# A change to a kernel

A Trainium2 kernel in raw Bass. Each change is traced through the code before it is run; then its result is given, and at the end why.

## The inputs

From the reference program:

~~~python
D_MODEL = 1024
BATCH = 1
SEQ = 256
DEPTH = 2
HEAD_DIM = 64
N_HEADS = D_MODEL // HEAD_DIM
MIX_WIDTH = N_HEADS * HEAD_DIM
N_MIXERS = 3
Q_BLOCK = 128
ROPE_THETA = 10000.0
EPS = 1e-6
NEG_INF = -1e30
BIG = 1e30
SCALE = HEAD_DIM ** -0.5
NSA_KV_HEADS = 4
NSA_CMP_LEN = 32
NSA_CMP_STRIDE = 16
NSA_SLC_LEN = 64
NSA_TOPK = 16
NSA_WINDOW = 512
NSA_Q_BLOCK = 64
A_IN = MIX_WIDTH + 6 * NSA_KV_HEADS * HEAD_DIM + 3 * N_HEADS + MIX_WIDTH
SWA_KV_HEADS = 2
SWA_WINDOW = 128
B_IN = MIX_WIDTH + 2 * SWA_KV_HEADS * HEAD_DIM + MIX_WIDTH
C_IN = 3 * MIX_WIDTH + N_HEADS + MIX_WIDTH
DEPTH_2 = 1
CHUNK = 64
N_META = 16
QBLK = 128
SB_HEADS = 8
SB_HEAD_DIM = D_MODEL // SB_HEADS
DF_HEADS = 8
DF_HEAD_DIM = D_MODEL // (2 * DF_HEADS)
SB_W = SB_HEADS * SB_HEAD_DIM
DF_QK_W = DF_HEADS * 2 * DF_HEAD_DIM
DF_V_W = DF_HEADS * 2 * DF_HEAD_DIM
IN_W = 3 * SB_W + 2 * DF_QK_W + DF_V_W
D_FF = -(-(8 * D_MODEL) // (3 * 256)) * 256
_drawn_inputs = setup_inputs
def setup_inputs(seed=0):
    out = dict(first_inputs(seed))
    for name, value in second_inputs(seed + 1).items():
        if name != "x":
            out[name + "_2"] = value
    return out
def setup_inputs(seed=0):
    import zlib
    import numpy as np
    out = dict(_drawn_inputs(seed))
    spreads = {}
    factors = {'norm_gains': 6.056,
     'a_q_gain': 8.0,
     'a_k_gain': 8.0,
     'a_cmp_pos': 3.177,
     'b_q_gain': 8.0,
     'b_k_gain': 8.0,
     'b_sinks': 64.0,
     'b_gate_2': 22.488,
     'lam_q1_2': 24.248,
     'subln_g_2': 71.064,
     'meta_2': 8.0,
     'norm_mix_g_2': 8.0,
     'w_gate_2': 4.451,
     'lam_k1_2': 7.657,
     'lam_q2_2': 8.0,
     'lam_k2_2': 8.0,
     'w_br_sb_2': 5.866,
     'norm_ffn_g_2': 8.0,
     'w_ffn_gate_2': 3.647,
     'w_ffn_up_2': 3.422,
     'w_ffn_down_2': 3.42}
    for name, (base, spread) in spreads.items():
        noise = np.random.default_rng([zlib.crc32(name.encode()), seed]).standard_normal(out[name].shape)
        drawn = base * np.exp(spread * noise) if base else spread * noise
        out[name] = jnp.asarray(drawn.astype(out[name].dtype))
    for name, factor in factors.items():
        out[name] = (out[name] * factor).astype(out[name].dtype)
    return out
~~~

## The kernel

This version passes the check below. Parts that the changes do not touch are left out, as marked.

~~~python
from contextlib import ExitStack
import numpy as np
import concourse.bass as bass
from concourse import mybir
F = mybir.dt.float32
R = mybir.dt.float32r
B16 = mybir.dt.bfloat16
I32 = mybir.dt.int32
ACT = mybir.ActivationFunctionType
ALU = mybir.AluOpType
X = mybir.AxisListType.X
P = 128
# ... lines 13 to 66 left out
        for half in range(2):
# ... lines 68 to 70 left out
        for half in range(2):
# ... lines 72 to 118 left out
def program(nc, io, out):
    chunks, first, NSUB = weight_plan(io)
    sub_of = []
    for n, (view, a, b, subs, how, s0) in enumerate(chunks):
        for j in range(subs):
            sub_of.append((n, j))
    with ExitStack() as ctx:
# ... lines 126 to 139 left out
        tmp = sb("tmp", [P, 1792])
# ... lines 141 to 149 left out
        ps = [pairs[i // 2][:, i % 2, :] for i in range(8)]
        S = {}
        for name in (
            "raw0 raw1 raw2 raw_first ones gain_ps pos_row pos_ps ld_cst ld_stage ld_gb ld_rows ld_pos ld_misc ld_w1 ld_w2 ld_meta ld_fin stored "
            "ld_x0 ld_x1 o_ps hi_ready lo_ready sub_used dve act pool "
            "staged conv gcol_ps gcol_sb "
# ... lines 156 to 169 left out
        tri = crr[:, 0:P]
        blk = crr[:, G_BLK - G_TRI:G_BLK - G_TRI + P]
        ones_neg = crr[:, G_ONE - G_TRI:G_ONE - G_TRI + P]
        minus_ones = crr[:, G_ONE - G_TRI:G_ONE - G_TRI + MP].bitcast(F)
        dist = crr[:, G_DIST - G_TRI:G_DIST - G_TRI + 448]
        qr = ar[:, 0:2048].rearrange("p (t n) -> p t n", t=2)
        zs = ar[:, 2048:4096].rearrange("p (a n) -> p a n", a=8)
        kd = [ar[:, 4096 + 1024 * i:5120 + 1024 * i].rearrange("p (t g u d) -> p t g u d", t=2, g=4, u=2) for i in range(4)]
        kT = [ar[:, 8192 + 1280 * i:9472 + 1280 * i].rearrange("p (g n) -> p g n", g=5) for i in range(2)]
        kT_pos = ar[:, 8192:10752].rearrange("p (k n) -> p k n", k=2)[:, :, 1024:1280]
        vv = [ar[:, 12288 + 512 * i:12800 + 512 * i].rearrange("p (t n) -> p t n", t=2) for i in range(2)]
        tabs = ar[:, 13312:14848].rearrange("p (i f t d) -> p i f t d", i=6, f=2, t=2)
        og = ar[:, 4096:6144].rearrange("p (a n) -> p a n", a=8)
        q_st = o2[:, :, :, :].rearrange("p i a n -> p (i a n)").rearrange("p (a u n) -> p a u n", a=8, u=2)
        p_buf = [ar[:, 8192:9216], ar[:, 9216:10240], tmp[:, 0:1024]]
        k_hi = o1_hi[:, :, :].rearrange("p (g b) n -> p g b n", b=2)
        k_lo = o1_lo[:, :, :].rearrange("p (g b) n -> p g b n", b=2)
        kc = id_slope[:, 0, :].rearrange("p (g i c) -> p g i c", g=4, i=2)
        vblk = [ar[:, 512 * i:512 * i + 512] for i in range(2)]
        pc = ar[:, 1024:1536]
        pcT = ar[:, 1536:2048]
        w1 = xn[:, :].rearrange("p (k l n) -> p k l n", k=2, l=16)
        rows_in = ar[0:56, 2048:2048 + P]
        sqT = ar[:, 0:2048].rearrange("p (a n) -> p a n", a=8)
        skT = ar[:, 2048:4352].rearrange("p (a n) -> p a n", a=8)
        sv = ar[:, 4352:7424].rearrange("p (t n) -> p t n", t=3)
        dqT = ar[:, 7424:9472].rearrange("p (a n) -> p a n", a=8)
        dkT = ar[:, 9472:11776].rearrange("p (a n) -> p a n", a=8)
        dv = ar[:, 11776:14848].rearrange("p (t n) -> p t n", t=3)
        gth = ar[:, 0:4096].rearrange("p (a n) -> p a n", a=16)
        odf = ar[:, 4352:6400].rearrange("p (t n) -> p t n", t=2)
        merged = ar[:, 7424:9472].rearrange("p (a n) -> p a n", a=8)
        ffa = ar[:, 9472:11520].rearrange("p (i n) -> p i n", i=4)
        fin_g = ar[:, 11776:12800]
        fin_y = ar[:, 0:2048].rearrange("p (t n) -> p t n", t=2)
        sm = small
        st_ss = sm[:, 744:760].rearrange("p (n t h) -> p n t h", n=4, t=2)
        st_var, st_rs = sm[:, 8:16], sm[:, 16:24]
        rp_ss, rp_va, rp_rs = sm[:, 24:32], sm[:, 32:40], sm[:, 40:48]
        gate = sm[:, 48:144].rearrange("p (t b h) -> p t b h", t=2, b=3)
        nmax = sm[:, 144:208]
        sums = sm[:, 208:272]
        facs = sm[:, 272:336]
        cmx, csum, cf0 = sm[:, 336:368], sm[:, 368:400], sm[:, 400:432]
        mhalf = sm[:, 432:448]
# ... lines 215 to 221 stand in the diff
        lam = sm[:, 482:490]
        hbias = sm[:, 490:506]
        r0, r1 = sm[:, 506:522], sm[:, 522:538]
        posb = sm[:, 538:539]
        hidT = sm[:, 540:604].rearrange("p (g c) -> p g c", g=4)
        kss = sm[0:64, 668:672]
        osd = sm[:, 672:720]
        m_st = sm[0:META, 720:723]
        pos_i = sb("pos_i", [1, T], I32)
        xg = tmp[:, 128:192].rearrange("p (g c) -> p g c", g=4)[:, :, 0:CMP]
        cmx_ps = ps[2][:, 64:144].rearrange("p (g c) -> p g c", g=5)[:, :, 0:CMP]
        xh = tmp[:, 0:64].rearrange("p (g c) -> p g c", g=4)[:, :, 0:CMP]
        vrep = tmp[64:P, 256:512].rearrange("p (g r c) -> p g r c", g=4, r=4)
        gl_raw = ar[0:96, 11264:11264 + T]
        k2 = tmp[0:64, 512:576]
        k2s = tmp[0:64, 576:640]
        kcd = tmp[0:64, 640:768]
        w2 = tmp[:, 1536:1600]
        gain_row = tmp[:, 0:D]
        gain_in = ar[0:1, 4096:4096 + D]
        ones_row = tmp[0:1, 1664:1664 + P]
        def q8(tt, p):
            return qr[:, tt, 512 * p:512 * p + 512].rearrange("p (h d) -> p h d", d=HD)
        def rawsub(s):
            n, j = sub_of[s]
            view, a, b, subs, how, s0 = chunks[n]
            t = raw[:, n % RAW, 0:a * b].rearrange("p (a b) -> p a b", a=a)
            if how == "rows":
                return t[:, j * a // subs:(j + 1) * a // subs, :], a // subs, b
            return t[:, :, j * b // subs:(j + 1) * b // subs], a, b // subs
        def split(ring, s):
            _, a, b = rawsub(s)
            if s == first["a_gl"]:
                lo = 0 if ring is w_hi else 48
                return w_hi[:, s % RING, 0:2 * a * b].rearrange("p (a b) -> p a b", a=a)[:, :, lo:lo + b]
            return ring[:, s % RING, 0:a * b].rearrange("p (a b) -> p a b", a=a)
        def zb_log(hh):
            return tmp[:, 384 * hh:384 * hh + (384 if hh < 4 else T)]
        ZB = (3, 4, 6, 7, 5)
        SKB = (0, 1, 2, 0, 1, 2, 0, 2)
        def tok(part, kt):
            return (h_hi, h_lo)[part][:, kt, 0:2 * COL[1]].rearrange("p (a b) -> p a b", b=COL[1])[:, :, 0:P]
        def both_parts(kt):
            return h[:, :, kt, 0:2 * COL[1]].rearrange("p i (a b) -> p i a b", b=COL[1])[:, :, :, 0:P]
        def bc(ap, shape, at):
# ... lines 267 to 298 left out
        def _(sp):
# ... lines 300 to 303 left out
            def weights(n):
                view, a, b, subs, how, s0 = chunks[n]
# ... lines 306 to 349 left out
        def _(pe):
# ... lines 351 to 454 left out
            def attention(z0):
# ... lines 456 to 473 left out
                def transposes(j):
# ... lines 475 to 480 left out
                    for i in range(4):
                        last = nc.tensor.transpose(ps[4 + j % 2][:, P * i:P * i + P], tmp[:, 512 * (j % 3) + P * i:512 * (j % 3) + P * i + P], ident)
# ... lines 483 to 604 left out
                        pe.wait_ge(S["p_exp"], NJ + 2 * n - 2)
                        out_first(s_out, 0)
                    if j > LAGW:
                        pv(j - LAGW - 1)
                pe.wait_ge(S["p_exp"], NJ + 2 * n)
            def out_first(s0, q):
                if q < 2:
                    pe.wait_ge(S["ot_lo"], 4 + q + 1)
                weights_ready(s0 + q)
                for j in range(2):
                    last = tm_half(s0 + q, j, 2 * (q % 2) + j, hx(h_hi), hx(h_lo), (2, 3) if q < 2 else (0, 1), k_last=KT)
                last.then_inc(S["sub_used"], 1)
            def out_projection(n, ready, base, step, s0, x, hi_lo):
                th, tl = hi_lo
                for q in range(4):
                    if n == 2:
                        if q:
                            out_first(s0, q)
                        continue
                    if q < 2:
                        pe.wait_ge(S[ready], base + step * (q + 1))
                    elif n == 3:
                        pe.wait_ge(S["y_df"], 8)
                    weights_ready(s0 + q)
                    for j in range(2):
                        last = tm_half(s0 + q, j, 2 * (q % 2) + j, x(th), x(tl), (0, 1) if q < 2 else (2, 3), k_last=KT)
                    last.then_inc(S["sub_used"], 1)
                def rows(q, tt):
                    s = s0 + 4 + q
                    wh, wl = split(w_hi, s), split(w_lo, s)
                    for j in range(2):
                        kt = 4 + 2 * (q % 2) + j
                        last = three(ps[2 * (q // 2) + tt][:, :], x(th)(kt)[tt], x(tl)(kt)[tt], wh[:, j, :], wl[:, j, :], False, kt == KT - 1)
                    return last
                for q in range(4):
                    if q < 2:
                        pe.wait_ge(S[ready], base + step * (q + 3))
                    weights_ready(s0 + 4 + q)
                    last = rows(q, 0)
                    if q % 2:
                        last.then_inc(S["o_ps"], 1)
                for q in range(4):
                    rows(q, 1).then_inc(S["sub_used"], 1)
                    if q == 2:
                        norm_transposes(n, 0)
            pe.wait_ge(S["ones"], 1)
# ... lines 651 to 661 stand in the diff
            pe.wait_ge(S["ld_rows"], 48)
            nc.tensor.transpose(ps[7][:, 0:56], rows_in, ident[0:56, 0:56]).then_inc(S["gcol_ps"], 1)
            tm_panel(first["a_q"] + 4, hx(h_hi), hx(h_lo), (2, 3))
            tm_panel(first["a_c"], hx(h_hi), hx(h_lo), (4, 5))
            pe.wait_ge(S["gcol_sb"], 1)
            tm_panel(first["a_s"], hx(h_hi), hx(h_lo), (6, 7))
            pe.wait_ge(S["rp_free"], 6)
            pe.wait_ge(S["rp_act"], 6)
            pe.wait_ge(S["rp_c"], 2)
            head_transposes(0, 0, k_tiles(0, 4) + k_tiles(1, 4))
            tm_panel(first["a_w"], hx(h_hi), hx(h_lo), (4, 5))
            s = first["a_gl"]
            weights_ready(s)
            pe.wait_ge(S["tq_c"], 4)
            both = w_hi[:, s % RING, 0:96 * KT].rearrange("p (a b) -> p a b", a=KT)
            for kt in range(KT):
                last = kt == KT - 1
                if last:
                    mm(ps[2][0:48, 0:T], both[:, kt, 0:48], tok(1, kt), start=False, stop=False, skip_group_check=True)
                o = mm(ps[2][0:96, 0:T], both[:, kt, :], tok(0, kt), start=kt == 0, stop=last)
                if not last:
                    mm(ps[2][0:48, 0:T], both[:, kt, 0:48], tok(1, kt), start=False, stop=False, skip_group_check=True)
            o.then_inc(S["sub_used"], 1)
            za = first["a_z"]
            pe.wait_ge(S["rp_free"], 8)
            pe.wait_ge(S["rp_act"], 8)
            pe.wait_ge(S["rp_out"], 4)
            head_transposes(4, 0, q_tiles(0))
            z_tiles(0, za, 0, 1)
            pe.wait_ge(S["gl_raw"], 1)
            for tt in range(2):
                o = nc.tensor.transpose(ps[3][:, 96 * tt:96 * tt + 96], gl_raw[:, P * tt:P * tt + P], ident[0:96, 0:96])
            o.then_inc(S["gl_ps"], 1)
            pe.wait_ge(S["cm_posw"], 1)
            cm_out = [cmx_ps[64 * k:64 * k + 64] for k in range(2)]
            for l in range(16):
                for k in range(2):
                    last = mm(cm_out[k], w1[:, k, l, :], kT[k][:, :, 2 * l:2 * l + 16 * (CMP - 1) + 1:16], start=l == 0, stop=l == 15)
            last.then_inc(S["cm_ps"], 1)
            pe.wait_ge(S["rp_free"], 10)
            head_transposes(6, 0, q_tiles(1))
            z_tiles(0, za, 1, 2)
            pe.wait_ge(S["rp_out"], 6)
            head_transposes(8, 0, k_tiles(2, 4))
            z_tiles(0, za, 2, 3)
# ... lines 707 to 903 left out
            def d_transposes(h):
# ... lines 905 to 907 left out
                w = tmp[:, 896 * (h % 2):896 * (h % 2) + 448]
# ... lines 909 to 1025 left out
        def _(act):
            nxt = [0]
            A = nc.scalar.activation
            def split_hi_to(n):
                while nxt[0] < min(n, NSUB):
                    s = nxt[0]
                    c = sub_of[s][0]
                    if s:
                        act.wait_ge(S[f"raw{c % RAW}"], 16 * (c // RAW + 1))
                    else:
                        act.wait_ge(S["raw_first"], 16)
                    if s >= RING:
                        act.wait_ge(S["sub_used"], s - RING + 1)
                    nc.scalar.copy(split(w_hi, s), rawsub(s)[0]).then_inc(S["hi_ready"], 1)
                    nxt[0] += 1
            def norm_stats(n, tt, half):
# ... lines 1042 to 1046 left out
                A(junk[:, :], xres[:, tt, 512 * half:512 * half + 512], ACT.Square, scale=float(D) ** -0.5, accum_out=st_ss[:, n, tt, half:half + 1])\
# ... lines 1048 to 1053 left out
            def norm_stage(n, s0):
                split_hi_to(s0 + 4 + RING)
                norm_stats(n, 0, 0)
                norm_stats(n, 0, 1)
                split_hi_to(s0 + 4 + RING + 1)
                norm_stats(n, 1, 0)
                split_hi_to(s0 + 4 + RING + 2)
                norm_hi(n, 0)
                split_hi_to(s0 + 4 + RING + 3)
                norm_stats(n, 1, 1)
                split_hi_to(s0 + 4 + RING + 4)
                norm_hi(n, 1)
            def head_item(done, bank, nq, v_dst, v_src, nth, free_need):
# ... lines 1067 to 1075 left out
                A(tmp[:, 1024:1024 + nq], ps[bank][:, 0:nq], ACT.Square).then_inc(S["rp_act"], 1)
# ... lines 1077 to 1097 left out
            def z_tanh(phase, z0, f):
                act.wait_ge(S["sub_used"], z0 + f + 1)
                A(zs[:, f, :], z_bank(phase, f)[:, 0:T], ACT.Tanh, scale=0.5).then_inc(S["z_t"], 1)
# ... lines 1101 to 1105 left out
            def attention(z0):
                for j in range(NJ + LAG + 2):
# ... lines 1108 to 1116 left out
                    if j < NJ:
# ... lines 1118 to 1123 left out
                        b, t = score_bank(j), tmp[:, 512 * (j % 3):512 * (j % 3) + 512]
                        for i in range(4 // (qt + 1)):
                            A(t[:, w * i:w * i + w], b[:, w * i:w * i + w], ACT.Exp, bias=nmax[:, c + i:c + i + 1], accum_out=sums[:, c + i:c + i + 1])\
                                .then_inc(S["p_exp" if i == 4 // (qt + 1) - 1 else "act"], 1)
                    if j == 1:
                        act.wait_ge(S["cm_sub"], 1)
                        A(pc, pc, ACT.Exp).then_inc(S["cm_exp"], 1)
# ... lines 1131 to 1134 left out
            def wide_attention(z0):
                n = len(WIDE)
                for j in range(n + LAGW + 3):
                    if 1 <= j < 5:
                        z_tanh(1, z0, 3 + j)
                    v = j - LAGW
                    if 0 <= v < n:
                        for u in range(2):
                            act.wait_ge(S["pt_ps"], NJ + 2 * v + u + 1)
                            if v >= 2 and u == 0:
                                act.wait_ge(S["pv"], NJ + v - 1)
                            nc.scalar.copy(xn[:, 1024 * (v % 2) + 512 * u:1024 * (v % 2) + 512 * u + 512], ps[4 + u]).then_inc(S["pt_sb"], 1)
                    if j < n:
                        qt, heads = WIDE[j]
                        w = P * (qt + 1)
                        nb = 4 // (qt + 1)
                        act.wait_ge(S["s_max"], NJ + j + 1)
                        if j >= 3:
                            act.wait_ge(S["pt_ps"], NJ + 2 * j - 4)
                        c = 8 * (j % 4)
                        b, t = score_banks(j), p_buf[j % 3]
                        A(facs[:, 32 + c:32 + c + 2 * nb], facs[:, 32 + c:32 + c + 2 * nb], ACT.Exp).then_inc(S["act"], 1)
                        for u in range(2):
                            for i in range(nb):
                                r = c + nb * u + i
                                A(t[:, 512 * u + w * i:512 * u + w * i + w], b[:, u, w * i:w * i + w], ACT.Exp, bias=nmax[:, r:r + 1],
                                  accum_out=sums[:, r:r + 1]).then_inc(S["p_exp" if i == nb - 1 else "act"], 1)
                    if j == 0:
                        z_tanh(1, z0, 3)
                        for i in range(2):
                            q_hi_wide(4 + i, i, 1)
                    for q in quads_after(j - LAGW - 2):
                        output_hi(1, q)
                    split_hi_to(z0 + z_done_wide(j) + RING)
            def out_hi(th):
                for i in range(4):
                    tt, half = i // 2, i % 2
                    act.wait_ge(S["ot_ps"], i + 1)
                    nc.scalar.copy(th[:, 4 * half:4 * half + 4, P * tt:P * tt + P],
                                   ps[4 + i][:, :].rearrange("p (a n) -> p a n", a=4)).then_inc(S["ot_hi"], 1)
            act.dma_start(gain_in, io["norm_gains"][0:1, :]).then_inc(S["ld_gain0"], 16)
            act.dma_start(pos_i[:, :], io["positions"]).then_inc(S["ld_pos"], 16)
            act.dma_start(cst[:, :], io["c_keep"]).then_inc(S["ld_cst"], 16)
            act.wait_ge(S["conv"], 2)
            A(sm[:, 0:1], sm[:, 540:541], ACT.Sin).then_inc(S["act"], 1)
            norm_stats(0, 0, 0)
            norm_stats(0, 0, 1)
            split_hi_to(1)
            norm_hi(0, 0)
# ... lines 1184 to 1195 stand in the diff
            for i in range(2):
                split_hi_to(first["a_c"] + 4 + RING - 1 + 2 * i)
                v = ps[4 + i][:, 256:512].rearrange("p (g d) -> p g d", g=4)
                head_item(first["a_c"] + 4, 4 + i, 0, kd[1][:, i], bc(v, [P, 4, 2, HD], 2), 0, 0)
            for j, n in enumerate(("a_s", "a_w")):
                for i in range(2):
                    split_hi_to(first[n] + 4 + RING - 1 + (2 if j == 0 else 1) * i)
                    b = (6, 4)[j] + i
                    head_item(first[n] + 4, b, 256, vv[j][:, i, :], ps[b][:, 256:512], 0, 4 + 2 * j + i)
                if n == "a_s":
                    for i in range(4):
                        c_copy(i, i // 2, i % 2)
            split_hi_to(first["a_gl"] + RING)
            act.wait_ge(S["sub_used"], first["a_gl"] + 1)
            nc.scalar.copy(gl_raw, ps[2][0:96, 0:T]).then_inc(S["gl_raw"], 1)
            za = first["a_z"]
            for i in range(2):
                q_hi(4 + i, 0, i)
            split_hi_to(za + 4)
            z_tanh(0, za, 0)
            act.wait_ge(S["gl_x"], 1)
            A(sm[:, 48:144], sm[:, 48:144], ACT.Tanh, scale=0.5).then_inc(S["gl_t"], 1)
            split_hi_to(za + 5)
            q_hi(6, 1, 0)
            act.wait_ge(S["cm_x"], 1)
            A(xg, xg, ACT.Tanh, scale=0.7978845608028654).then_inc(S["cm_t"], 1)
            q_hi(7, 1, 1)
            z_tanh(0, za, 1)
            split_hi_to(za + 6)
            for i in range(2):
                key_hi(8 + i, 0, 0, i, 4)
            z_tanh(0, za, 2)
            split_hi_to(za + 7)
            for i in range(2):
                key_hi(10 + i, 0, 1, i, 4)
            for f in range(3, 6):
                z_tanh(0, za, f)
                split_hi_to(za + f + 5)
            attention(za)
            norm_stage(1, first["a_out"])
            base = first["b_q"] + 4
            for i in range(2):
                split_hi_to(base + RING - 1 + i)
                head_item(base, i, 512, None, None, 0, 8 + i)
            for i in range(2):
# ... lines 1241 to 1243 left out
            A(ar[0:META, 4096:5120], meta_in, ACT.Square, accum_out=m_st[:, 0:1]).then_inc(S["m_sq"], 1)
# ... lines 1245 to 1266 left out
            for f in range(8):
                split_hi_to(first["sq"] + f + RING)
                act.wait_ge(S["sub_used"], first["sq"] + f + 1)
                A(sqT[:, f, :], ps[f % 4][:, 0:T], ACT.Copy, scale=float(P) ** -0.5).then_inc(S["fm_act"], 1)
            def z_exp(quad, hh):
# ... lines 1272 to 1275 left out
                A(l, ps[ZB[hh]][:, 0:l.shape[-1]], ACT.Abs).then_inc(S["zb_abs"], 1)
                act.wait_ge(S["zb_abs"], 2 * (5 * quad + hh) + 1)
                A(l, l, ACT.Exp, scale=-1.0).then_inc(S["zb_abs"], 1)
            def z_logs(quad):
                act.wait_ge(S["zb_abs"], 10 * quad + 10)
                for hh in range(5):
                    A(zb_log(hh), zb_log(hh), ACT.Ln, bias=1.0).then_inc(S["zb_ln"], 1)
# ... lines 1283 to 1286 left out
            def z_weights(quad, hh):
                act.wait_ge(S["zb_la"], 5 * quad + hh + 1)
                a = xn[:, 384 * hh:384 * hh + (384 if hh < 4 else T)]
                A(a, a, ACT.Exp).then_inc(S["zb_a"], 1)
# ... lines 1291 to 1349 left out
            A(lam[:, 2:4], lam[:, 0:2], ACT.Exp).then_inc(S["lam"], 1)
            def df_squares(h):
                act.wait_ge(S["d_o"], h + 1)
                for tt in range(2):
# ... lines 1354 to 1356 left out
                    A(xn[:, 1280:1280 + P], odf[:, tt, P * h:P * h + P], ACT.Square, accum_out=osd[:, n:n + 1]).then_inc(S["odn_sq"], 1)
            for u in range(16):
# ... lines 1359 to 1363 left out
                t = tmp[:, 896 * (h % 2) + 448 * c:896 * (h % 2) + 448 * c + 448]
                A(t[:, 0:160], b[:, 0:160], ACT.Exp, bias=nmax[:, 2 * u:2 * u + 1], accum_out=sums[:, 2 * u:2 * u + 1]).then_inc(S["act"], 1)
                A(t[:, 160:448], b[:, 160:448], ACT.Exp, bias=nmax[:, 2 * u + 1:2 * u + 2], accum_out=sums[:, 2 * u + 1:2 * u + 2]).then_inc(S["d_p"], 1)
# ... lines 1367 to 1370 left out
                A(gth[:, u, :], ps[u % 2][:, 0:T], ACT.Tanh, scale=0.5, bias=hbias[:, u:u + 1]).then_inc(S["gt_t"], 1)
# ... lines 1372 to 1390 left out
            for tt in range(2):
                A(ffa[:, tt, :], ps[tt][:, :], ACT.Tanh, scale=0.5).then_inc(S["f_t"], 1)
                split_hi_to(s + 8 + tt)
            s += 8
            for p in range(2, FFP):
                split_hi_to(s + 1 + RING)
                act.wait_ge(S["sub_used"], s + 2)
                nc.scalar.copy(tmp[:, 0:512].rearrange("p (f n) -> p f n", f=2), pairs[0][:, :, T:2 * T]).then_inc(S["f_c"], 1)
# ... lines 1399 to 1401 left out
                A(ffa[:, p % 2, :], tmp[:, 0:512], ACT.Tanh, scale=0.5).then_inc(S["f_t"], 1)
# ... lines 1403 to 1408 left out
                nc.scalar.copy(tmp[:, 512:1024].rearrange("p (f n) -> p f n", f=2), pairs[1][:, :, T:2 * T]).then_inc(S["f_c"], 1)
# ... lines 1410 to 1414 left out
            outd = out.rearrange("b (t p) d -> p (b t) d", p=P)
            for tt in range(2):
                for half in range(2):
                    act.wait_ge(S["x_new"], 13 + 2 * tt + half)
                    A(xn[:, D * tt + 512 * half:D * tt + 512 * half + 512], xres[:, tt, 512 * half:512 * half + 512], ACT.Square, scale=float(D) ** -0.5,
                      accum_out=osd[:, 44 + 2 * tt + half:45 + 2 * tt + half]).then_inc(S["fin_sq"], 1)
            for tt in range(2):
                act.wait_ge(S["fin_x"], 2 * tt + 1)
                act.wait_ge(S["fin_rstd"], tt + 1)
                A(fin_y[:, tt, 0:512], fin_y[:, tt, 0:512], ACT.Copy, scale=osd[:, 34 + tt:35 + tt]).then_inc(S["fin_a"], 1)
                act.wait_ge(S["fin_a"], tt + 1)
                act.dma_start(outd[:, tt, 0:512], fin_y[:, tt, 0:512]).then_inc(S["stored"], 16)
        @block.vector
        def _(dve):
            V = nc.vector
            nxt = [0]
            chain = [0]
            def link(ins):
                chain[0] += 1
                ins.then_inc(S["dve"], 1)
                dve.wait_ge(S["dve"], chain[0])
            def split_lo_to(n):
                while nxt[0] < min(n, NSUB):
                    s = nxt[0]
                    dve.wait_ge(S["hi_ready"], s + 1)
                    if s >= RING:
                        dve.wait_ge(S["sub_used"], s - RING + 1)
                    V.tensor_tensor(split(w_lo, s), rawsub(s)[0], split(w_hi, s).bitcast(F), ALU.subtract).then_inc(S["lo_ready"], 1)
                    nxt[0] += 1
            def norm_lo(n, tt):
                for half in range(2):
                    dve.wait_ge(S["n_hi"], 4 * n + 2 * tt + half + 1)
                    c = COL[tt]
                    V.tensor_tensor(h_lo[:, 4 * half:4 * half + 4, c:c + P], ps[4 + 2 * tt + half][:, :].rearrange("p (a n) -> p a n", a=4),
                                    h_hi[:, 4 * half:4 * half + 4, c:c + P].bitcast(F), ALU.subtract).then_inc(S["n_lo"], 1)
            def norm_apply(n, tt):
                c = 2 * n + tt
                if tt == 0:
                    dve.wait_ge(S["n_sq"], 4 * n + 2)
                    V.tensor_scalar(st_var[:, c:c + 1], st_ss[:, n, 0, 0:1], st_ss[:, n, 0, 1:2], EPS, ALU.add, ALU.add).then_inc(S["n_ss"], 1)
                if n:
                    dve.wait_ge(S[f"ld_gain{n}"], 16)
                else:
                    dve.wait_ge(S["gain_ps"], 2)
                dve.wait_ge(S["n_rstd"], 2 * n + tt + 1)
                for half in range(2):
                    a = 512 * half
                    gain = gain_row[:, a:a + 512] if n else ps[2 + half][:, :]
                    V.scalar_tensor_tensor(out=xn[:, D * tt + a:D * tt + a + 512], in0=xres[:, tt, a:a + 512], scalar=st_rs[:, c:c + 1],
                                           in1=gain, op0=ALU.mult, op1=ALU.mult).then_inc(S["n_xn"], 1)
            def rope_item(i, done_act, bank, heads, tab, tt, out, norm_i):
                w = heads * HD
                dve.wait_ge(S["rp_act"], done_act)
                if norm_i is not None:
                    link(V.tensor_reduce(rp_ss[:, 0:heads], tmp[:, 1024:1024 + w].rearrange("p (h d) -> p h d", d=HD), X, ALU.add))
                    if norm_i:
                        dve.wait_ge(S["rp_rstd"], norm_i)
                    V.tensor_scalar(rp_va[:, 0:heads], rp_ss[:, 0:heads], 1.0 / HD, EPS, ALU.mult, ALU.add).then_inc(S["rp_sum"], 1)
                b = ps[bank][:, 0:w].rearrange("p (h d) -> p h d", d=HD)
                t1 = tmp[:, 0:w].rearrange("p (h d) -> p h d", d=HD)
                t2 = tmp[:, 512:512 + w].rearrange("p (h d) -> p h d", d=HD)
                C, Sn = tabs[:, tab, 0, tt, :], tabs[:, tab, 1, tt, :]
                V.tensor_tensor(t1, b, bc(C, [P, heads, HD], 1), ALU.mult).then_inc(S["dve"], 1)
                V.tensor_tensor(t2[:, :, 0:32], b[:, :, 32:64], bc(Sn[:, 0:32], [P, heads, 32], 1), ALU.mult).then_inc(S["dve"], 1)
                V.tensor_tensor(t2[:, :, 32:64], b[:, :, 0:32], bc(Sn[:, 32:64], [P, heads, 32], 1), ALU.mult).then_inc(S["rp_free"], 1)
                chain[0] += 2
                dve.wait_ge(S["dve"], chain[0])
                dve.wait_ge(S["rp_free"], i + 1)
                a, b = (bc(t1, [P, heads, 2, HD], 2), bc(t2, [P, heads, 2, HD], 2)) if out.shape[-2] == 2 else (t1, t2)
                done = "rp_c" if norm_i is None else "rp_raw"
                V.tensor_tensor(out, a, b, ALU.add).then_inc(S[done], 1)
                dve.wait_ge(S[done], tt + 1 if norm_i is None else norm_i + 1)
            def q_lo(e, tt, half):
                dve.wait_ge(S["tq_hi"], e - 3)
                b = tbank(0, e)[:, :].rearrange("p (a n) -> p a n", a=4)
                for u, (lo, to) in enumerate(((0, 64), (64, 0))):
                    dst = q_st[to:to + 64, 4 * half:4 * half + 4, u, P * tt:P * tt + P]
                    hi_ = q_st[lo:lo + 64, 4 * half:4 * half + 4, u, P * tt:P * tt + P]
                    V.tensor_tensor(dst, b[lo:lo + 64], hi_.bitcast(F), ALU.subtract).then_inc(S["tq_dve" if u else "dve"], 1)
                chain[0] += 1
            def q_lo_wide(e, tt, half):
                dve.wait_ge(S["tq_hi"], 8 + e + 1)
                at = (slice(None), slice(4 * half, 4 * half + 4), slice(P * tt, P * tt + P))
                V.tensor_tensor(o2_lo[at], tbank(1, e)[:, :].rearrange("p (a n) -> p a n", a=4), o2_hi[at].bitcast(F), ALU.subtract).then_inc(S["tq_dve"], 1)
            def key_lo(e, phase, br, tt, groups):
                dve.wait_ge(S["tq_hi"], 8 + e + 1 if phase else e - 3)
                b = tbank(phase, e)[:, 0:P * groups].rearrange("p (a n) -> p a n", a=groups)
                V.tensor_tensor(k_lo[:, 0:groups, br, P * tt:P * tt + P], b, k_hi[:, 0:groups, br, P * tt:P * tt + P].bitcast(F), ALU.subtract)\
                    .then_inc(S["tq_dve"], 1)
            def meta_tokens():
                dve.wait_ge(S["m_ps"], 1)
                V.tensor_tensor(mt, ps[5][:, 0:P].rearrange("p (a n) -> p a n", a=KT), bc(gcol[:, 0:8], [P, KT, META], 2), ALU.mult).then_inc(S["m_mt"], 1)
            def meta_halves():
                dve.wait_ge(S["m_mt"], 1)
                keys = [t[:, :, P:P + MP].rearrange("p a (r n) -> p a r n", n=META) for t in (h_hi, h_lo)]
                rows = h_hi[:, :, KEYS:KEYS + P].rearrange("p a (r i n) -> p a r i n", i=2, n=META)
# ... lines 1511 to 1619 left out
                        z_gate(1, 3 + j)
                    if j == 0:
                        z_gate(1, 3)
                        for i in range(2):
                            q_lo_wide(4 + i, i, 1)
                        dve.wait_ge(S["m_rstd"], 1)
                        V.tensor_scalar(meta_in, meta_in, m_st[:, 2:3], None, ALU.mult).then_inc(S["m_n"], 1)
                    if j == 1:
                        meta_tokens()
                    for q in quads_after(j - LAGW - 2):
                        output_lo(1, q)
                    if j == n:
                        meta_halves()
                    for q in quads_after(j - LAGW - 1):
                        dve.wait_ge(S["pv"], NJ + j - LAGW)
                        gated(q)
                    split_lo_to(z0 + z_done_wide(j - 1) + RING)
            def out_lo(th, tl):
                for i in range(4):
                    tt, half = i // 2, i % 2
                    dve.wait_ge(S["ot_hi"], 8 + i + 1)
                    V.tensor_tensor(tl[:, 4 * half:4 * half + 4, P * tt:P * tt + P], ps[4 + i][:, :].rearrange("p (a n) -> p a n", a=4),
                                    th[:, 4 * half:4 * half + 4, P * tt:P * tt + P].bitcast(F), ALU.subtract).then_inc(S["ot_lo"], 1)
            def residual(n, s0, tt, half):
                if tt == 0:
                    dve.wait_ge(S["o_ps"], 2 * n - 2 + half + 1)
                else:
                    dve.wait_ge(S["sub_used"], s0 + 6 + 2 * half)
                xx = xres[:, tt, 512 * half:512 * half + 512]
                V.scalar_tensor_tensor(out=xx, in0=ps[2 * half + tt][:, :], scalar=0.5, in1=xx, op0=ALU.mult, op1=ALU.add)\
                    .then_inc(S["x_new"], 1)
            def norm_stage(n, s0):
                split_lo_to(s0 + 4 + RING)
                residual(n, s0, 0, 0)
                residual(n, s0, 0, 1)
                norm_apply(n, 0)
                residual(n, s0, 1, 0)
                split_lo_to(s0 + 4 + RING + 1)
                norm_lo(n, 0)
                residual(n, s0, 1, 1)
                split_lo_to(s0 + 4 + RING + 3)
                norm_apply(n, 1)
                split_lo_to(s0 + 4 + RING + 4)
                norm_lo(n, 1)
            V.memset(mhalf, -0.5).then_inc(S["conv"], 1)
            V.memset(sm[:, 540:604], 0.0).then_inc(S["conv"], 1)
# ... lines 1666 to 1671 stand in the diff
            link(V.tensor_tensor(ang.rearrange("p (t d) -> p t d", t=2), bc(cst[:, C_IF:C_IF + 32], [P, 2, 32], 1), bc(posf, [P, 2, 32], 2), ALU.mult))
            MAGIC = 12582912.0
            two_pi = 2.0 * np.pi
            c1 = 6.28125
            c2 = float(np.array([int(np.float32(two_pi - c1).view(np.uint32)) & 0xFFFFF000], np.uint32).view(np.float32)[0])
            c3 = float(two_pi - c1 - c2)
            r, k = tmp[:, 128:256], tmp[:, 256:384]
            r2, k2_, ang2 = r.rearrange("p (f n) -> p f n", f=2), k.rearrange("p (f n) -> p f n", f=2), bc(ang, [P, 2, 64], 1)
# ... lines 1680 to 1697 stand in the diff
            link(V.tensor_copy(tabs[:, 1, 0, :, 0:32], cs))
            link(V.tensor_copy(tabs[:, 1, 0, :, 32:64], cs))
            link(V.tensor_scalar(tabs[:, 1, 1, :, 0:32], sn, -1.0, None, ALU.mult))
            link(V.tensor_copy(tabs[:, 1, 1, :, 32:64], sn))
            dve.wait_ge(S["ld_gb"], 64)
            for i in (0, 4):
                link(V.tensor_scalar(gb[:, i, :], gb[:, i, :], HD ** -0.5, None, ALU.mult))
            def head_tables(i, n):
                t, g = tabs[:, i:i + n], gb[:, i:i + n, :]
                link(V.tensor_tensor(t[:, :, 0], bc(tabs[:, 1, 0], [P, n, 2, HD], 1), bc(g, [P, n, 2, HD], 2), ALU.mult))
                for a, b in ((0, 32), (32, 0)):
# ... lines 1709 to 1715 stand in the diff
            V.tensor_copy(gcol[:, :], ps[7][:, 0:56]).then_inc(S["gcol_sb"], 1)
            dve.wait_ge(S["gcol_sb"], 1)
            dve.wait_ge(S["cm_pos"], 1)
            V.tensor_copy(kT_pos[:, :, 0:32:2], gcol[:, 24:56].rearrange("p (k l) -> p k l", k=2)).then_inc(S["cm_posw"], 1)
            dve.wait_ge(S["conv"], 4)
            for i in range(4):
                split_lo_to(first["a_q"] + 4 * (i // 2) + 4 + RING - 1 + 2 * (i % 2))
                rope_item(i, i + 1, i, 8, 0, i % 2, q8(i % 2, i // 2), i)
            for i in range(2):
                split_lo_to(first["a_c"] + 4 + RING - 1 + 2 * i)
                rope_item(4 + i, 5 + i, 4 + i, 4, 1, i, kd[0][:, i], None)
            for j, n in enumerate(("a_s", "a_w")):
                for i in range(2):
                    split_lo_to(first[n] + 4 + RING - 1 + (2 if j == 0 else 1) * i)
                    rope_item(6 + 2 * j + i, 7 + 2 * j + i, (6, 4)[j] + i, 4, 2 + j, i, kd[2 + j][:, i], 4 + 2 * j + i)
            split_lo_to(first["a_gl"] + RING)
            za = first["a_z"]
            for i in range(2):
                q_lo(4 + i, 0, i)
            dve.wait_ge(S["gl_ps"], 1)
            glv = ps[3][:, 0:192].rearrange("p (t i n) -> p t i n", t=2, i=2)
            glo = sm[:, 48:144].rearrange("p (t n) -> p t n", t=2)
            V.tensor_copy(glo, glv[:, :, 0]).then_inc(S["gl_x0"], 1)
            dve.wait_ge(S["gl_x0"], 1)
            V.tensor_tensor(glo, glo, glv[:, :, 1], ALU.add).then_inc(S["gl_x"], 1)
            z_gate(0, 0)
            split_lo_to(za + 4)
            dve.wait_ge(S["gl_t"], 1)
            V.tensor_scalar(sm[:, 48:144], sm[:, 48:144], 0.5, 0.5, ALU.mult, ALU.add).then_inc(S["gates"], 1)
            split_lo_to(za + 5)
            dve.wait_ge(S["cm_ps"], 1)
            link(V.tensor_copy(posb, cmx_ps[:, 4, 0:1]))
            link(V.tensor_scalar(xh, cmx_ps[:, 0:4], posb, None, ALU.add))
            link(V.tensor_tensor(xg, xh, xh, ALU.mult))
            link(V.tensor_scalar(xg, xg, 0.044715, 1.0, ALU.mult, ALU.add))
            V.tensor_tensor(xg, xg, xh, ALU.mult).then_inc(S["cm_x"], 1)
            q_lo(6, 1, 0)
            dve.wait_ge(S["cm_t"], 1)
            V.scalar_tensor_tensor(out=hidT[:, :, 0:CMP], in0=xg, scalar=1.0, in1=xh, op0=ALU.add, op1=ALU.mult).then_inc(S["cm_hid"], 1)
            q_lo(7, 1, 1)
            dve.wait_ge(S["cm_hid"], 1)
            V.tensor_copy(vrep, bc(hidT[64:P], [64, 4, 4, 16], 2)).then_inc(S["cm_hid"], 1)
            z_gate(0, 1)
            split_lo_to(za + 6)
            key_lo(8, 0, 0, 0, 4)
# ... lines 1761 to 1923 left out
            pr = tmp[:, 0:P].rearrange("p (i d) -> p i d", i=2)
# ... lines 1925 to 1951 left out
            for h in range(10):
                if h >= 8:
                    split_lo_to(first["br_sb"] + h - 5)
                if h < 8:
# ... lines 1956 to 1962 left out
                    t0 = tmp[:, 896 * (h % 2):896 * (h % 2) + 448]
                    t1 = tmp[:, 896 * (h % 2) + 448:896 * (h % 2) + 896]
# ... lines 1965 to 2007 left out
            for f in range(10):
                if f < 8:
                    split_lo_to(first["br_df"] + f + RING)
                    dve.wait_ge(S["sub_used"], first["br_df"] + f + 1)
                    t = tmp[:, 1280 + T * (f % 2):1280 + T * (f % 2) + T]
# ... lines 2013 to 2032 left out
            def both_halves(p, up):
                dve.wait_ge(S["f_c"], 2 * (p - 2) + up + 1)
                t = tmp[:, 512 * up:512 * up + 512].rearrange("p (f n) -> p f n", f=2)
                V.tensor_tensor(t, t, pairs[up][:, :, 0:T], ALU.add).then_inc(S["f_s"], 1)
            for p in range(2, FFP):
# ... lines 2038 to 2041 left out
                V.scalar_tensor_tensor(out=ffa[:, p % 2, :], in0=ffa[:, p % 2, :], scalar=1.0, in1=tmp[:, 0:512], op0=ALU.add, op1=ALU.mult)\
# ... lines 2043 to 2053 left out
                V.tensor_tensor(ffa[:, 2 + p % 2, :], ffa[:, p % 2, :], tmp[:, 512:1024], ALU.mult).then_inc(S["f_a"], 1)
# ... lines 2055 to 2076 left out
        def _(pool):
# ... lines 2078 to 2098 left out
            def weigh():
                for j, (qt, heads, brs) in enumerate(JOBS):
                    nb, c = 4 // (qt + 1), 4 * (j % 8)
                    pool.wait_ge(S["p_fac"], j + 1)
                    t = tmp[:, 512 * (j % 3):512 * (j % 3) + 512].rearrange("p (r n) -> p r n", r=nb)
# ... lines 2104 to 2184 left out
~~~

## The check

Each version is built for the chip and then run in the instruction-level simulator with its race detector on. The run must end, and the outputs must be finite and agree with the reference within bounds. A version can fail by a data race, a semaphore race, a deadlock, NaN or inf, wrong values, a read of memory that it has not written, or a refusal by the build. The simulator fills memory that was never written with NaN and refuses most reads of bytes that still belong to an earlier tile.

## Change 1, to the kernel above

~~~diff
--- before.py
+++ after.py
@@ -215,7 +215,7 @@
         sink = sm[:, 448:464]
         nsink = sm[:, 464:480]
         pos_row = ar[0:1, 5120:5120 + T]
-        posf = ps[4][:, 0:2]
+        posf = ps[7][:, 56:58]
         lamv = gb[:, 0:4, :]
         meta_in = ar[0:META, 5120:6144]
         mt = ar[:, 7168:7296].rearrange("p (a n) -> p a n", a=KT)
@@ -651,11 +651,10 @@
             pe.wait_ge(S["ld_gain0"], 16)
             for half in range(2):
                 mm(ps[2 + half][:, :], ones_row, gain_in[:, 512 * half:512 * half + 512], start=True, stop=True).then_inc(S["gain_ps"], 1)
-                if half == 0:
-                    pe.wait_ge(S["pos_row"], 1)
-                    for t in range(2):
-                        last = mm(posf[:, t:t + 1], pos_row[:, P * t:P * t + P], ones_row[:, 0:1], start=True, stop=True)
-                    last.then_inc(S["pos_ps"], 1)
+            pe.wait_ge(S["pos_row"], 1)
+            for t in range(2):
+                last = mm(posf[:, t:t + 1], pos_row[:, P * t:P * t + P], ones_row[:, 0:1], start=True, stop=True)
+            last.then_inc(S["pos_ps"], 1)
             pe.wait_ge(S["ld_cst"], 16)
             norm_transposes(0, 0)
             first_panel(0, first["a_q"], (0, 1))
@@ -1184,12 +1183,12 @@
             split_hi_to(2)
             norm_stats(0, 1, 0)
             norm_stats(0, 1, 1)
-            act.wait_ge(S["staged"], 1)
-            A(tmp[:, 0:128], tmp[:, 128:256], ACT.Sin).then_inc(S["staged"], 1)
             split_hi_to(4)
             norm_hi(0, 1)
             s0 = first["a_q"]
-            split_hi_to(s0 + 4)
+            split_hi_to(s0 + 5)
+            act.wait_ge(S["staged"], 1)
+            A(tmp[:, 0:128], tmp[:, 128:256], ACT.Sin).then_inc(S["staged"], 1)
             for i in range(4):
                 split_hi_to(first["a_q"] + 4 * (i // 2) + 4 + RING - 1 + 2 * (i % 2))
                 head_item(s0 + 4 * (i // 2) + 4, i, 512, None, None, 0, i)
@@ -1666,6 +1665,13 @@
             V.memset(ones_row, 1.0).then_inc(S["ones"], 1)
             dve.wait_ge(S["ld_pos"], 16)
             V.tensor_copy(pos_row, pos_i[:, :]).then_inc(S["pos_row"], 1)
+            norm_apply(0, 0)
+            split_lo_to(1)
+            norm_lo(0, 0)
+            split_lo_to(2)
+            norm_apply(0, 1)
+            split_lo_to(4)
+            norm_lo(0, 1)
             dve.wait_ge(S["ld_cst"], 16)
             dve.wait_ge(S["pos_ps"], 1)
             ang = tmp[:, 384:448]
@@ -1680,18 +1686,12 @@
             link(V.tensor_scalar(k[:, 0:64], ang, 1.0 / two_pi, None, ALU.mult))
             link(V.tensor_scalar(k[:, 64:128], ang, 1.0 / two_pi, 0.25, ALU.mult, ALU.add))
             link(V.tensor_scalar(k, k, MAGIC, MAGIC, ALU.add, ALU.subtract))
-            norm_apply(0, 0)
-            split_lo_to(1)
-            norm_lo(0, 0)
-            split_lo_to(2)
             link(V.scalar_tensor_tensor(out=r2, in0=k2_, scalar=-c1, in1=ang2, op0=ALU.mult, op1=ALU.add))
             link(V.scalar_tensor_tensor(out=r, in0=k, scalar=-c2, in1=r, op0=ALU.mult, op1=ALU.add))
             link(V.scalar_tensor_tensor(out=r, in0=k, scalar=-c3, in1=r, op0=ALU.mult, op1=ALU.add))
             link(V.tensor_scalar(r[:, 64:128], r[:, 64:128], float(np.pi / 2), None, ALU.add))
             V.tensor_scalar(r, r, 3.1415925, -3.1415925, ALU.min, ALU.max).then_inc(S["staged"], 1)
-            norm_apply(0, 1)
-            split_lo_to(4)
-            norm_lo(0, 1)
+            split_lo_to(5)
             dve.wait_ge(S["staged"], 2)
             sn = tmp[:, 0:64].rearrange("p (t d) -> p t d", t=2)
             cs = tmp[:, 64:128].rearrange("p (t d) -> p t d", t=2)
@@ -1709,7 +1709,6 @@
                     link(V.tensor_tensor(t[:, :, 1, :, a:a + 32], bc(tabs[:, 1, 1, :, a:a + 32], [P, n, 2, 32], 1),
                                          bc(g[:, :, b:b + 32], [P, n, 2, 32], 2), ALU.mult))
             head_tables(0, 1)
-            split_lo_to(5)
             head_tables(2, 4)
             split_lo_to(6)
             dve.wait_ge(S["gcol_ps"], 1)
~~~

### Trace

1. The diff, hunk by hunk.
 - `posf` moves from `ps[4][:, 0:2]` to `ps[7][:, 56:58]`, in PSUM bank 7.
 - PE: the wait on `pos_row`, the two `posf` matmuls and the `pos_ps` increment move from after the first gain matmul to after the second.
 - ScalarE: `staged` >= 1 and the `Sin` over `tmp[:, 128:256]` move from before `split_hi_to(4)`/`norm_hi(0, 1)` to after `split_hi_to(s0 + 5)`, which was `s0 + 4`.
 - VectorE: `norm_apply(0, 0)`, `split_lo_to(1)`, `norm_lo(0, 0)`, `split_lo_to(2)`, `norm_apply(0, 1)`, `split_lo_to(4)` and `norm_lo(0, 1)` now stand before the wait on `pos_ps` and the `ang` instruction.
 - VectorE: the same calls leave the range reduction, and `split_lo_to(5)` now stands before `staged` >= 2.
 - VectorE: the old `split_lo_to(5)` between the two `head_tables` calls goes.

2. PE order. `gain_ps` goes to 1 and 2 without any wait between. Then `pos_row` >= 1 is needed. VectorE produces it with `V.tensor_copy(pos_row, pos_i[:, :])`, which needs only `ld_pos` 16 and stands before `norm_apply(0, 0)`. The later `gain_ps` >= 2 in `norm_apply(0, 0)` therefore waits on matmuls that do not wait on VectorE any further. No cycle arises here.

3. ScalarE and VectorE handshake. Could the postponed `Sin` block? VectorE now goes through both norm halves first, needing `n_sq`, `n_rstd`, `n_hi` and `hi_ready` up to 4. ScalarE does `split_hi_to(4)` and `norm_hi(0, 1)` before its `staged` wait, so those come. VectorE then increments `staged` to 1, and its `split_lo_to(5)` needs `hi_ready` 5. ScalarE does `split_hi_to(5)` before waiting on `staged`, so it needs nothing from the reduction. If slot reuse applies to sub 4, the need is `sub_used` 1 or less, for which the first panel needs lo parts that VectorE has already issued. Both engines proceed: `staged` 1, `Sin`, `staged` 2. The body of `first_panel` is left out, but its printed inputs are supplied before this point.

4. SBUF scratch. `ang` is `tmp[:, 384:448]`, `r` is 128:256 and `k` is 256:384. The norm calls with n = 0 take the gain from `ps[2 + half]`, not `gain_row`, so they do not touch `tmp[:, 0:1024]`. `ones_row` is at 1664 and up. ScalarE's first `head_item` comes after its `Sin` and writes `tmp[:, 1024:1536]`. These ranges stay apart, and the `link` waits within the reduction are unchanged.

5. Who writes bank 7 before the first read of the moved `posf`? The matmuls write `ps[7][:, 56]` and `ps[7][:, 57]`, one fp32 column each, for 128 partitions. They precede `norm_transposes(0, 0)` in PE order. The reader is `bc(posf, [P, 2, 32], 2)` in the `ang` multiply. The question is whether another PE write reaches columns 56 and 57 between the two.

6. `norm_lo(n, tt)` reads `ps[4 + 2 * tt + half][:, :]` as four blocks of 128 columns. For (0, 0) the banks are 4 and 5; for (0, 1) they are 6 and 7. With half = 1 it consumes all 512 columns of bank 7, as the transposed second token tile, and subtracts `h_hi`. So the transposes for tt = 1 must write `ps[7][:, 0:512]`, which includes 56:58. The body of `norm_transposes` is left out, but this full-bank read settles which columns they fill.

7. Time order of that write. Its source is `xn[:, D:2*D]`, written by `norm_apply(0, 1)`. The `posf` matmuls need only `pos_row` and stand ahead of the printed `norm_transposes(0, 0)`. The Trainium skill's PSUM page states that matmuls start and complete in program order, so `posf` lands first and the tt = 1 transposes replace it. VectorE passes `n_hi` >= 3 and 4 in `norm_lo(0, 1)`, which follow ScalarE's copy out of those transposes, and only afterwards reads `posf`. `pos_ps` reached 1 long before, and the wait on it says nothing about the overwrite.

8. Before the change, `ang` was computed from `ps[4][:, 0:2]` before `norm_apply(0, 0)`. PE had no xn to transpose then, so the position columns were still intact. The moved calls removed exactly that protection. Bank 7 would be safe for a read before `norm_apply(0, 0)`, but the read now stands after it.

9. What VectorE gets: partition p reads columns 56 and 57 of the first 128-column block. These are normalised, gain-scaled features of two tokens, in place of the positions of tokens p and 128 + p. Both are ordinary finite values, written by PE, so neither NaN nor an unwritten read follows. The angle is wrong by up to hundreds of radians. The `MAGIC` rounding and the clip at 3.1415925 keep `Sin`'s input in range, so `tabs` are finite and wrong. `tabs[:, 1]` feeds `head_tables` and hence the RoPE of q and every rotated k. Relative phases between tokens become arbitrary, and with q and k gains multiplied by 8 the attention scores move strongly.

10. Another access to bank 7: `nc.tensor.transpose(ps[7][:, 0:56], rows_in, ...)` waits for `ld_rows` 48. It writes columns 0:56, disjoint from 56:58. Does anything order it behind VectorE's `posf` read? Nothing printed does: the first panel can use lo parts up to 4, all made before `ang`. The Trainium skill's PSUM page says that a TensorE write and a VectorE read in one bank and quadrant collide even at disjoint columns if simultaneous. In time, though, the panel's matmuls for the second token tile stand between `norm_lo(0, 1)` and this transpose, while VectorE reads `posf` in one short instruction directly after `norm_lo(0, 1)`. This is a possible collision, with no shared bytes. The later `tm_panel` into banks 6 and 7 waits on `gcol_sb`, which VectorE raises after `ang`, so that one is ordered.

11. Weighing. The overwrite of `posf` is certain on every schedule and fully ordered by semaphores through `n_hi`, so it would show as finite wrong rotations. The unordered disjoint-column access to bank 7 is a lesser, possible bank conflict. No deadlock is expected. The forecast is wrong output values, with a data race report as the alternative.

Verdict before the run: it gives wrong values (chance of passing: 3 in 100).

### Result

The version failed with a data race.

~~~text
PsumBankConflict: PSUM bank conflict (core 0): PE WRITE(banks3) and the earlier DVE READ(banks3) both use PSUM bank 7, partitions 0-31, and nothing orders them: the earlier instruction is DVE instruction #18 and engine PE is only synchronized with DVE instructions through #17.
Prior Instruction I-7519 : DVE TensorTensor wait:S[pos_ps]>=1 out=[dt.float32@tmp_set+384:[[1792, 128], [1, 64]]] in=[dt.float32@cst_set+200:[[232, 128], [0, 2], [1, 32]], dt.float32@banks3_set+568:[[1024, 128], [1, 2], [0, 32]]] op=AluOpType.mult  update:S[dve]++1
Current Instruction I-388 :  PE Matmult wait:S[ld_rows]>=48 out=[dt.float32@banks3_set+512:[[1024, 128], [1, 56]]] in=[dt.float32@cst_set:[[232, 56], [1, 56]], dt.float32@ar_set+2048:[[14848, 56], [1, 128]]] start_tensor_calc=True stop_tensor_calc=True is_transpose=True tile_size=(64, 128) tile_position=(0, 0)  update:S[gcol_ps]++1
~~~

## Trying a fix

Step 10 found this conflict: DVE #18 is the `ang` multiply, whose read of `ps[7]` columns 56:58 follows #17, the last `norm_lo(0, 1)` subtract; PE's `gcol_ps` transpose is ordered only through #17. Steps 5 to 8 give the overwrite. Only `ang` must precede the norms.

~~~diff
--- before.py
+++ after.py
@@ -1666,4 +1666,8 @@
             dve.wait_ge(S["ld_pos"], 16)
             V.tensor_copy(pos_row, pos_i[:, :]).then_inc(S["pos_row"], 1)
+            dve.wait_ge(S["ld_cst"], 16)
+            dve.wait_ge(S["pos_ps"], 1)
+            ang = tmp[:, 384:448]
+            link(V.tensor_tensor(ang.rearrange("p (t d) -> p t d", t=2), bc(cst[:, C_IF:C_IF + 32], [P, 2, 32], 1), bc(posf, [P, 2, 32], 2), ALU.mult))
             norm_apply(0, 0)
             split_lo_to(1)
@@ -1673,8 +1677,4 @@
             split_lo_to(4)
             norm_lo(0, 1)
-            dve.wait_ge(S["ld_cst"], 16)
-            dve.wait_ge(S["pos_ps"], 1)
-            ang = tmp[:, 384:448]
-            link(V.tensor_tensor(ang.rearrange("p (t d) -> p t d", t=2), bc(cst[:, C_IF:C_IF + 32], [P, 2, 32], 1), bc(posf, [P, 2, 32], 2), ALU.mult))
             MAGIC = 12582912.0
             two_pi = 2.0 * np.pi
~~~

The linked `ang` instruction completes before any `n_xn` increment, so the transposes that need `xn`, and PE's later `gcol_ps` write, are ordered behind its PSUM read. `ang` then stays in `tmp[:, 384:448]`, which the n = 0 norm calls do not touch. PE raises `pos_ps` without waiting for the norms, so no cycle appears. The delayed `Sin` and the rest of the reduction keep their new places. A fault in left-out code remains a small risk. Chance of passing: 93 in 100.

The patched version passed the check.

The run confirms that the patched version closes the report; it was not run on a chip. The patch cures the fault and gives up one part: the `ld_cst` and `pos_ps` waits and the `ang` multiply again precede the norms. "Only `ang` must precede the norms" is too strict: it is enough that the last VectorE read of the two columns precedes `norm_apply(0, 0)`, as step 8 says, and that read could also be a copy to SBUF. That the tt = 1 transposes wait on `n_xn` is likely, since `norm_transposes` is left out.

## Why change 1 failed

The deciding rule, in the message and the Trainium skill's PSUM page, is that two engines in one bank and quadrant need ordering whatever the columns. Before the change, the `posf` read was in bank 4 and stood ahead of `norm_apply(0, 0)`. After it the read is in bank 7 as DVE #18, while the message shows PE ordered only through #17 when it issues the `gcol_ps` transpose. On a chip an actual overlap would raise `PSUM_COLLISION`; whether the two meet in time is not run. The overwrite would give wrong rotations there regardless of that timing.

The trace in hindsight. Step 10 found the exact pair and the missing order. That the panel's matmuls stand between may hold in time, but nothing in it makes PE wait for DVE #18, and the detector asks only whether the two are ordered. Step 11 went wrong in calling the conflict "lesser, possible". It also ranked wrong values first, although outputs are compared only after the run and the race stops it earlier.

Steps 5 to 9 describe a second real fault, the overwritten `posf`. It follows from the printed lines, with the likely writes of `norm_transposes`, but no run shows its values. The patched version does not have it, because the read again stands before the norm calls.

To carry over. When a PSUM read is moved behind the instructions whose increments the next PE writer depends on, count which VectorE instruction PE is last synchronized with, per bank and quadrant. A gap in time or disjoint columns does not close the race, and the check reports it before any output is compared.
